# A change to a kernel

A Trainium2 kernel in raw Bass. Each change is traced through the code before it is run; then its result is given, and at the end why.

## The inputs

From the reference program:

~~~python
D_MODEL = 1024
BATCH = 1
SEQ = 256
DEPTH = 1
N_MIXERS = 2
EPS = 1e-6
ATT_Q_HEADS = 16
ATT_KV_HEADS = 4
ATT_GROUP = ATT_Q_HEADS // ATT_KV_HEADS
ATT_HEAD_DIM = 64
WINDOW = 128
ATT_BLOCK = 128
REL_BUCKETS = 32
REL_MAX_DIST = 128
RET_HEADS = 4
RET_QK_DIM = D_MODEL // RET_HEADS
RET_V_DIM = 2 * RET_QK_DIM
RET_CHUNK = 128
ROPE_BASE = 10000.0
FFN_HIDDEN = -(-8 * D_MODEL // (3 * 256)) * 256
DEPTH_2 = 2
GRID_W = 64
CTX_LEN = 256
LN_EPS = 1e-5
HEAD_DIM = 64
N_HEADS_A = D_MODEL // (2 * HEAD_DIM)
V_DIM = 2 * HEAD_DIM
QK_W = N_HEADS_A * 2 * HEAD_DIM
V_W = N_HEADS_A * V_DIM
ATTN_OUT = V_W
ATTN_SCALE = HEAD_DIM ** -0.5
Q_BLOCK = 128
ROPE_AXIS_PAIRS = HEAD_DIM // 4
CHUNK = 128
SGU_GROUPS = 4
SGU_W = D_MODEL // 2
SGU_GC = SGU_W // SGU_GROUPS
AB_IN = 2 * QK_W + V_W + 2 * SGU_W
AB_OUT = ATTN_OUT + SGU_W
AB_SPLITS = [QK_W, 2 * QK_W, 2 * QK_W + V_W, 2 * QK_W + V_W + SGU_W]
POOL_WINDOWS = (2, 4, 8, 16)
N_POOL_GROUPS = len(POOL_WINDOWS)
P_HEADS = 8
def setup_inputs(seed=0):
    out = dict(first_inputs(seed))
    for name, value in second_inputs(seed + 1).items():
        if name != "x":
            out[name + "_2"] = value
    return out
def setup_inputs(seed=0):
    import zlib
    import numpy as np
    out = dict(_drawn_inputs(seed))
    spreads = {}
    factors = {'att_sink': 64.0,
     'mix_norm_pre': 3.535,
     'mix_norm_post': 2.702,
     'ffn_norm_post': 3.246,
     'ada_b_2': 2.995,
     'diff_lam_2': 5.476,
     'diff_norm_g_2': 23.652,
     'sgu_ln_g_2': 22.225,
     'sgu_ln_b_2': 45.488,
     'sgu_b_2': 7.431,
     'pool_scale_2': 4.878}
    for name, (base, spread) in spreads.items():
        noise = np.random.default_rng([zlib.crc32(name.encode()), seed]).standard_normal(out[name].shape)
        drawn = base * np.exp(spread * noise) if base else spread * noise
        out[name] = __import__('jax').numpy.asarray(drawn.astype(out[name].dtype))
    for name, factor in factors.items():
        out[name] = (out[name] * factor).astype(out[name].dtype)
    return out
~~~

## The kernel

This version passes the check below. Parts that the changes do not touch are left out, as marked.

~~~python
from contextlib import ExitStack
import numpy as np
import concourse.bass as bass
from concourse import mybir
F32 = mybir.dt.float32
F32R = mybir.dt.float32r
U32 = mybir.dt.uint32
I32 = mybir.dt.int32
ALU = mybir.AluOpType
ACT = mybir.ActivationFunctionType
X = mybir.AxisListType.X
D = 1024
EPS = 1e-6
LN_EPS = 1e-5
ALPHA = 4.0 ** 0.25
HID = 2816
NEG = -1e30
QKV, WO, FI, FO, IN, AO, END = 0, 6, 10, 32, 43, 59, 65
QKV_ORDER = [0, 1, 4, 5, 2, 3]
WIN_ORDER = [0, 4, 8, 1, 5, 9, 2, 6, 10, 3, 7, 11, 14, 15, 12, 13]
AO_ORDER = [0, 1, 2, 4, 5, 3]
MOD_SLICE = [0, 1, 2, 3, 3, 4, 5, 6, 7, 8]
RING = list(range(2, 11)) + [13, 14, 15]
EARLY = {0: [7, 8, 9, 10], 1: [9, 10, 6, 13]}
class Once:
    def __init__(self, e):
        self.e, self.seen = e, {}
    def wait_ge(self, sem, value):
        if self.seen.get(id(sem), 0) < value:
            self.e.wait_ge(sem, value)
            self.seen[id(sem)] = value
def vada(m):
    return m + 1 + min(max(m - 23, 0), 8)
def quarters(n):
    return 8 if IN <= n < AO and 4 <= WIN_ORDER[n - IN] < 12 else 4
def make_plan():
    plan = []
    P = lambda *t: plan.append(t)
    turn = [0]
    def bank(rot):
        turn[0] += 1
        return rot[turn[0] % len(rot)]
    def ada(*ms):
        for m in ms:
            P("lda", m)
            P("ada", m)
    def gemm(n, *banks):
        for q in range(quarters(n)):
            P("gq", n, q, *banks)
    def split(n):
        P("split", n, 0)
        P("split", n, 1)
    def mod(s, b):
        P("modp", s, b)
        P("mod", s, b)
    def xt(i, c, b):
        P("xp", i, c, b)
        P("xt", i, c, b)
        if c:
            P("xl", i, c - 1)
        if c == 7:
            P("xl", i, c)
    def row(w, h, b):
        if h == 0:
            P("rowv", w)
        else:
            P("rowp", w, h - 1, b)
            P("rowa", w, h - 1, b)
    low, first = (0, 1, 2), (0, 1, 2, 4, 5, 6, 7, 3)
# ... lines 70 to 150 left out
    at = {2 * k: 24 + k for k in range(8)} | {18: 32, 20: 33}
# ... lines 152 to 165 left out
    at = {0: [34], 1: [35], 2: [36], 3: [37], 4: [38], 5: [39], 8: [40, 41], 9: [42]}
# ... lines 167 to 182 left out
    split(IN + 1)
    def products():
        group, rope, pend = 0, 0, None
        for i in range(16):
# ... lines 187 to 207 left out
    mods = {47: 6, 55: 7, 63: 8}
    due = []
    def step(b):
        while due:
            mod(due.pop(), b)
        m = next(steps, None)
        if m is not None:
            ada(m)
            if m in mods:
                due.append(mods[m])
    def turn_head(h, b):
        P("xp", 4, h, b)
        P("xt", 4, h, b)
        P("xl", 4, h)
    def part(i):
        n = AO + i
        for q in range(4):
            P("gq", n, q)
            yield
            if q == 3 and i < 4:
                P("ldw", n + 2)
                split(n + 2)
    def fillers():
        yield from products()
        for i in range(5):
            yield from part(i)
# ... lines 234 to 242 left out
        next(g)
    norms = {(14, 2): 0, (15, 0): 1, (15, 4): 2, (16, 0): 3}
    gates = {(16, 3): 0, (16, 4): 1, (17, 1): 2, (17, 3): 3}
    units = range(16)
    for n in range(18):
        for k in range(5):
            if k == 0:
# ... lines 250 to 274 left out
                    P("dn", n)
                if n > 4 and n % 4 == 1:
                    P("hs2", n // 4 - 1)
            if k == 4 or k == 0 and n % 2:
                step(5 if n < 15 else 2)
            if n in (6, 7, 8) and k == 4:
                row(2, n - 6, 5)
            if (n, k) in norms:
                P("gn", norms[n, k])
            if (n, k) in gates:
                P("gate", gates[n, k], k % 2)
            if (n, k) == (17, 0):
# ... lines 287 to 304 left out
        pass
    high = (4, 5, 6)
    def column(ly, s4, i):
        b = high[(4 * s4 + i) % 3]
        pq, last = ("pq", ly, s4, i, 0, 256), ("pqe", ly, s4, i, 0, 256, b)
        return pq + (0, 4, b), pq + (4, 8, b), last
    def narrow(ly, t, s4, i, b):
        lo, hi = 128 * t, 128 * t + 128
        return ("pq", ly, s4, i, lo, hi, 0, 8, b), ("pqe", ly, s4, i, lo, hi, b)
    def ramp(ly):
        P("tt", ly, 0)
        for i in range(2):
            plan.extend(narrow(ly, 0, 0, i, 4 + i))
        P("rt", ly, 0, 0, 0)
        if ly == 0:
            P("rn", 0, 1)
            P("modp", 9, 1)
        else:
            P("po", 1)
        pieces = [("rt", ly, 0, 0, piece) for piece in range(1, 6)]
        early = 5 if ly else 2
        plan.extend(pieces[:early])
        for i in range(2, 4):
            plan.extend(narrow(ly, 0, 0, i, 2 + i))
        plan.extend(pieces[early:])
        P("rt", ly, 0, 1, 0)
        if ly == 0:
            P("mod", 9, 1)
        for i in range(2):
            plan.extend(narrow(ly, 0, 1, i, 4 + i))
        P("h", ly, 0)
        P("ldq", ly, 6)
        P("ldq", ly, 7)
    def rowsteps(w, b):
        yield [("rowv", w)]
        for q in range(2):
            yield [("rowp", w, q, b)]
            yield [("rowa", w, q, b)]
    def between(ly):
        for t in range(2):
            yield [("x", 2 * (2 * ly) + t)]
        if ly == 0:
            yield [("cols",)]
            for w in (5, 6, 7, 8):
                yield from rowsteps(w, 3)
        else:
            yield from rowsteps(9, 3)
        yield [("ldr", 2 * ly + 1)]
    def behind_peer(t):
        yield [("brn", t)]
        yield from ([], [])
        for half in range(2):
            yield [("btp", t, half)]
            yield [("bte", t, half)]
        yield []
        yield [("x", 2 + t)]
    def pool_in(t, s2, b):
        for q in range(2):
            yield [("pi", t, s2, q, b)]
            yield []
        yield [("pie", t, s2, b)]
    def rest(ly):
        if ly == 0:
            yield [("ldp", 0), ("ldp", 1)]
            yield from behind_peer(0)
            yield from pool_in(0, 0, 4)
        else:
            yield [("frn", 0)]
            yield [("x", 6), ("out", 0)]
    def beside(ly):
        at = [[] for _ in range(256)]
        for head in range(1, 16):
            t, h = divmod(head, 8)
            start, apart = {1: (3, 1), 2: (16, 2)}.get(head, (16 * head - 20, 3))
            if head > 1:
                at[start - (2 if head == 2 else 6)].append(("rt", ly, t, h, 0))
            for piece in range(1, 6):
                at[start + apart * (piece - 1)].append(("rt", ly, t, h, piece))
            if t == 0 and h > 2:
                for q in range(2):
                    one, two, copy = column(ly, h // 2, 2 * (h % 2) + q)
                    at[start - (13 if q else 20)].append(one)
                    at[start - (10 if q else 16)].append(two)
                    at[start - (7 if q else 12)].append(copy)
        if ly:
            at[1].append(("rn", ly, 1))
        at[1 + ly].append(("rnb", ly, 1))
        at[5].append(("tt", ly, 1))
        for i, j in enumerate((8, 10, 12, 14, 17, 20)):
            products, copy = narrow(ly, 1, i // 4, i % 4, 6)
            at[j].append(products)
            at[j + 2].append(copy)
        at[30].append(("h", ly, 1))
# ... lines 398 to 403 left out
    def experts(ly):
        at = beside(ly)
        for m in range(256):
            n = 256 * ly + m
            P("ga", n)
            P("dot", n)
            P("tail", n)
            plan.extend(at[m])
    def go(steps):
        for what in steps:
            plan.extend(what)
    def pool(t):
        for c in range(8):
            P("band", t, c, bank(low))
        for c in range(8):
            P("grp", t, c, bank(low))
    P("rn", 0, 0)
    P("ldq", 0, 0)
    P("ldq", 0, 1)
# ... lines 423 to 432 left out
    for s2 in range(2):
# ... lines 434 to 440 left out
    P("ldk", 1)
    for i in range(2, 6):
        P("ldq", 1, i)
    pool(0)
    P("po", 0)
    P("rn", 1, 0)
    pool(1)
    ramp(1)
    experts(1)
    P("frn", 1)
    P("x", 7)
    P("out", 1)
    return plan
def tenants(plan):
    last, count, where = {}, {}, {}
    rings = {"w": [0, 1, 2, 11, 12], "q": [0, 1], "p": [14, 15, 2, 3, 7, 8]}
    turn = {k: 0 for k in rings}
    used, held, gathers = {k: -1 for k in RING}, {}, 0
    for kind, *a in plan:
        if kind == "ring3":
            rings["w"] = [0, 1, 2]
        if kind == "po":
            used[2] = used[3] = -1
        if kind == "pq" and a[2] == 3 and a[4] == 256 and a[6] == 8:
            for k in [k for k, what in held.items() if what == tuple(a[:2])]:
                held[k] = gathers + 8
        ring = {"ldw": "w", "lda": "w", "ldq": "q", "ldp": "p"}.get(kind)
        if ring is None and kind != "ga":
            continue
        name = (kind, *a)
        if kind == "ga":
            gathers += 1
            free = [k for k in RING if k not in held or isinstance(held[k], int) and held[k] <= gathers]
            k = min(free, key=lambda k: used[k])
            held.pop(k, None)
            used[k] = gathers
        elif kind == "ldq" and 2 <= a[1] < 6:
            k = EARLY[a[0]][a[1] - 2]
            held[k] = (a[0], a[1] // 2)
        else:
            if kind == "ldp" and a[0] < 2:
                ring = "q"
            k = rings[ring][turn[ring] % len(rings[ring])]
            turn[ring] += 1
        own = (k, kind == "ga")
        where[name] = (k, count.get(own, 0), last.get(k))
        count[own] = count.get(own, 0) + 1
        last[k] = name
    return where
class Count:
    def __init__(self):
        self.n = 0
    def up(self):
        self.n += 1
        return self.n
NAME = {"xp": 3, "xt": 3, "mod": 2, "modp": 2, "gq": 3, "evac": 2, "rowp": 3, "rowa": 3, "pi": 4, "pie": 3, "band": 3, "grp": 3,
        "btp": 3, "bte": 3, "pqe": 5, "gate": 2}
class Places:
    def __init__(self, plan):
        self.at, count = {}, {}
        self.bank, self.ev, self.rs, self.rn = {}, {}, {}, {}
# ... lines 502 to 564 left out
    def __call__(self, *name):
        return self.at[name]
    @staticmethod
    def on_dve(kind, t, half):
        return half == 1 and t == (0 if kind == "tt" else 1)
def build(nc, I, out):
    ctx = ExitStack()
    with ctx:
        BASE = 16512
        plan = make_plan()
        nth = Places(plan)
        where = tenants(plan)
        def at(name, kb, shape, dt=F32):
            return nc.alloc_sbuf_tensor_at(name, shape, dt, offset=BASE + int(kb * 1024))
        small_at = [52 * 1024]
        def sb(name, shape, dt=F32):
            n = 4 * int(np.prod(shape[1:]))
            o = small_at[0]
            small_at[0] += (n + 31) // 32 * 32
            assert small_at[0] <= 60 * 1024
            return nc.alloc_sbuf_tensor_at(name, shape, dt, offset=BASE + o)
        def sem(name):
            return ctx.enter_context(nc.semaphore(name))
        XS = at("XS", 0, [128, 2, D])
        H = at("H", 8, [128, 2, D])
        R = [at(f"R{i}", 16 + 4 * i, [128, D]) for i in range(6)]
        CP = at("CP", 40, [128, 912])
        ident, cosT, sinT = CP[:, 0:128], CP[:, 128:384], CP[:, 384:640]
        rotM, iota, flip = CP[:, 640:768], CP[:, 768:784], CP[:, 784:912]
        ACC = at("ACC", 44, [128, 2048])
        junk = at("junk", 60, [128, 1024])[:, :]
        XH, XL = at("XH", 64, [128, 8, 256], F32R), at("XL", 72, [128, 8, 256], F32R)
        WH = [at(f"WH{i}", 104 + 16 * i, [128, 2048], F32R) for i in range(2)]
        WL = [at(f"WL{i}", 112 + 16 * i, [128, 2048], F32R) for i in range(2)]
        XT = at("XT", 204, [128, 3, 256])
        QT, KT, VV = at("QT", 136, [128, 8, 256]), at("KT", 144, [128, 2, 256]), at("VV", 146, [128, 2, 256])
        BE = at("BE", 148, [128, 16, 384])
        Pb = [at(f"P{i}", kb, [128, 2, 256]) for i, kb in enumerate((172, 174, 176, 178, 202))]
        PTb = [at(f"PT{i}", 180 + 2 * i, [128, 4, 128]) for i in range(2)]
        ZB = at("ZB", 184, [128, 5, 16])
        AOH, AOL = at("AOH", 8, [128, 8, 256], F32R), at("AOL", 194, [128, 8, 256], F32R)
        tabk, relb, tabs = at("tabk", 186, [32, 1024]), at("relb", 190, [32, 16]), at("tabs", 191, [16, 512])
        GH, GL = at("GH", 136, [128, 22, 256], F32R), at("GL", 158, [128, 22, 256], F32R)
        SIL = [at(f"SIL{i}", 180 + 2 * i, [128, 512]) for i in range(3)]
        ACX = at("ACX", 190, [128, 2048])
        CH, CL = at("CH", 136, [128, 8, 256], F32R), at("CL", 144, [128, 8, 256], F32R)
        K2, V2, Q2 = at("K2", 152, [128, 8, 512]), at("V2", 168, [128, 4, D]), at("Q2", 184, [128, 8, 256])
        uT, gv = at("uT", 192, [128, 4, 256]), at("gv", 196, [128, 2, 512])
        RO = [at(f"RO{i}", 200 + 2 * i, [128, 512]) for i in range(2)]
        GSH, GSL = at("GSH", 136, [128, 4, 256], F32R), at("GSL", 140, [128, 4, 256], F32R)
        Eb = [at(f"E{i}", 24 + 2 * i, [128, 512]) for i in range(6)]
        aTb = [at(f"AT{i}", 36 + 2 * i, [128, 512]) for i in range(2)]
        OB = [at(f"OB{i}", 60 + 2 * i, [128, 4, 128]) for i in range(2)]
# ... lines 618 to 622 left out
        HT = at("HT", 64, [128, 8, 256])
        PQ, KK = at("PQ", 104, [128, 16, 256]), at("KK", 120, [128, 16, 128])
        SCR = at("SCR", 200, [128, 1280])
        S2, CD, CE, EQ = SCR[:, 0:256], SCR[:, 256:512], SCR[:, 512:768], SCR[:, 768:1280]
        dgb = [at(f"dg{i}", 205 + 0.5 * i, [128, 128]) for i in range(4)]
        Z, mT, m2 = at("Z", 104, [128, 2, D]), at("mT", 144, [128, 8, 256]), at("m2", 152, [128, 8, 256])
        WS = [at(f"W{i}", 80 + 8 * i, [128, 2048]) for i in range(3)] + [
# ... lines 630 to 632 left out
        SM = at("SM", 200, [128, 3, 128])
# ... lines 634 to 636 left out
        CS = sb("CS", [128, 24])
        MC = [sb(f"MC{i}", [128, 48]) for i in range(3)]
        MX = sb("MX", [128, 16])
        G1c, G2c, G2c2 = sb("G1c", [128, 16]), sb("G2c", [128, 8]), sb("G2c2", [128, 16])
        GN, tiny = sb("GN", [128, 1]), sb("tiny", [128, 1])
        SZ = sb("SZ", [128, 16])
        bs, mv = sb("bs", [128, 2, 2, 6]), sb("mv", [128, 2, 2])
        st = sb("st", [128, 64])
        SK = sb("SK", [128, 16])
        TV, TI, TF = sb("TV", [128, 2, 16]), sb("TI", [128, 2, 16], U32), sb("TF", [128, 2, 16])
        BV, BI = sb("BV", [128, 16]), sb("BI", [128, 16], U32)
        BA, BAf, IA = sb("BA", [128, 32], U32), sb("BAf", [128, 32]), sb("IA", [128, 48])
        EI = [sb(f"EI{i}", [128, 128], I32) for i in range(2)]
        GT = [sb(f"GT{i}", [128, 128]) for i in range(2)]
        DOT, CF, CG = sb("DOT", [128, 128]), sb("CF", [128, 128]), sb("CG", [128, 128])
        mg = sb("mg", [128, 2])
        lam = st[:, 16:17]
        PS = ctx.enter_context(nc.psum_tensor("PS", [128, 8, 512], F32))
        tab_d = nc.dram_tensor("rel_tab", [16, 512], F32, kind="Internal")
# ... lines 656 to 661 left out
        def small_src(name):
            a = I[name]
            if name in ("ln_g_2", "ln_b_2"):
                a = a[0, 1:2, :]
            if len(a.shape) == 1:
                return a.rearrange("(a b) -> a b", b=128)
            return a.rearrange("r (a b) -> (r a) b", b=128)
        def spread(src):
            return src.partition_broadcast(128).rearrange("p a n -> p (a n)")
        def yb(t):
            return PS[:, 4 + 2 * t:6 + 2 * t, :].rearrange("p a b -> p (a b)")
        def fb(t):
            return PS[:, 2 * t:2 * t + 2, :].rearrange("p a b -> p (a b)")
        def two(b):
            return PS[:, b, :].rearrange("p (c n) -> p c n", c=2)
        def chunk(x, i, t):
            return x[:, i, t * 128:(t + 1) * 128]
        def heads(ap):
            return ap.rearrange("p (a b) -> p a b", a=8)
# ... lines 681 to 687 left out
        d_gath = {k: sem(f"d_gath{k}") for k in RING}
        g_init, g_an, g_gn8, g_own, g_fold = (sem("g_" + n) for n in ("init", "an", "gn8", "own", "fold"))
        (p_small, p_mod, p_xt, p_bias, p_part, p_y, p_as, p_at, p_ao, p_row, p_rope, p_ds, p_dt, p_do, p_gate, p_tt,
         p_pq, p_rt, p_dg, p_pi, p_band, p_grp, p_po) = (sem("p_" + n) for n in (
             "small", "mod", "xt", "bias", "part", "y", "as", "at", "ao", "row", "rope", "ds", "dt", "do", "gate",
             "tt", "pq", "rt", "dg", "pi", "band", "grp", "po"))
        p_x = sem("p_x")
        (a_cs, a_sq, a_rt, a_nm, a_hi, a_xtm, a_xth, a_ev, a_ff, a_as, a_at, a_ao, a_rv, a_row, a_lam, a_gsq, a_ds,
         a_dt, a_ob, a_tt, a_pq, a_ex, a_ge, a_cg, a_dg, a_pi, a_band, a_grp) = (sem("a_" + n) for n in (
# ... lines 697 to 703 left out
                 "ad", "an", "ao", "gc", "nb", "adh", "add", "ff", "ffl", "s12", "rp", "rope", "lam", "gn", "gm", "gvn",
                 "gb", "gx", "dm", "dn", "hs", "sc", "rb", "rn", "tt", "r7", "sub", "ei", "gt", "h",
                 "x", "cols", "dot"))
        def scores(t, h):
            return 3 - h if t == 0 and h < 2 else 7
        def slot(*name):
            k, n, _ = where[name]
            return WS[k], d_gath[k] if name[0] == "ga" else d_slot[k], 16 * (n + 1)
        def vacated(name):
            kind, *a = name
            if kind == "ldw":
                return v_lo, 2 * a[0] + 2
            if kind == "lda":
                return v_ada, vada(a[0])
            if kind == "ldq":
                return p_pq, nth.last_pq[a[0], a[1] // 2]
            if kind == "ga":
                return p_dg, a[0] + 1
            if a[0] < 4:
                return p_pi, nth("pi", 1, a[0] // 2, a[0] % 2)
            if a[0] < 6:
                return (p_band, 16) if a[0] == 4 else (p_grp, 16)
            return p_po, 1
        def last_in(k):
            return [name for name, place in where.items() if place[0] == k][-1]
        y_free = [vacated(last_in(11)), vacated(last_in(12))]
        ROWS = [(MC[0][:, 16:24], R[0], R[1][:, :], 0.0), (MC[0][:, 40:48], R[1], junk, 0.0),
# ... lines 731 to 734 left out
        XTS = [(H, XH, XL, G1c, MC[0]), (H, XH, XL, G2c, MC[0][:, 24:32]), (XS, XH, XL, G1c, MC[1]),
# ... lines 736 to 749 left out
        def in_kind(n):
            t = WIN_ORDER[n - IN]
            return "q" if t < 4 else "k" if t < 8 else "v" if t < 12 else "u" if t < 14 else "g"
        def slab(w, r0, c0):
            return w[r0:r0 + 512, c0:c0 + 512].rearrange("(k p) n -> p k n", p=128)
        def by_k(ap, k):
            return ap[:, :].rearrange("p (k n) -> p k n", k=k)
        def arena(ly):
            return (p_part, 65) if ly == 0 else (p_po, 1)
        def tt_done(name):
            return nth.tt_a[name], nth.tt_v[name]
        block = ctx.enter_context(nc.Block())
        @block.sync
        def _(e):
            w = Once(e)
            for kind, *a in plan:
# ... lines 766 to 773 left out
                elif kind in ("ldw", "lda", "ldq", "ldp"):
# ... lines 775 to 779 left out
                    if (kind, *a) == ("ldp", 2):
                        w.wait_ge(*slot("ga", 253)[1:])
                    d = WS[k]
                    if kind == "ldw":
# ... lines 784 to 838 left out
                elif kind == "ldk":
                    w.wait_ge(*(arena(0) if a[0] == 0 else (p_rt, 16)))
                    e.dma_start(KK[:, :, :], I["k_keysT"][a[0]].rearrange("c k n -> k c n")).then_inc(d_k, 16)
                elif kind == "out":
# ... lines 843 to 848 left out
        def _(e):
            w = Once(e)
            for kind, *a in plan:
# ... lines 852 to 883 left out
                elif kind == "fold":
                    ly = a[0]
                    w.wait_ge(d_r1, 16 * (2 * ly + 1))
                    w.wait_ge(a_row, 10 if ly == 0 else 18)
                    if ly == 0:
                        w.wait_ge(p_xt, nth("xp", 4, 7))
                    else:
                        w.wait_ge(v_dot, 256)
                    e.tensor_tensor(junk, R[1][:, :], R[2][:, :], ALU.mult).then_inc(g_own, 1)
                    w.wait_ge(g_own, 2 * ly + 1)
# ... lines 894 to 896 left out
                elif kind == "ga":
                    n = a[0]
                    ly, t, j = n // 256, n // 128 % 2, n % 128
                    k, _, before = where["ga", n]
                    w.wait_ge(v_ei, nth("rt", ly, t, j // 16, 5))
                    if before:
                        w.wait_ge(*vacated(before))
# ... lines 904 to 910 left out
        def _(e):
            w = Once(e)
            def act(o, i, f, **kw):
                return e.activation(o, i, f, **kw)
            def sqrt_of(z, n, scale=1.0):
                w.wait_ge(v_ms, n)
                act(z, z, ACT.Sqrt, scale=scale).then_inc(a_rt, 1)
            for kind, *a in plan:
# ... lines 919 to 964 left out
                elif kind == "split":
                    n, i = a
                    d, arrived, count = slot("ldw", n)
                    z = slice(1024 * i, 1024 * i + 1024)
                    w.wait_ge(arrived, count)
                    if n >= 2:
                        w.wait_ge(p_part, n - 1)
# ... lines 972 to 993 left out
                elif kind == "evac":
# ... lines 995 to 1008 left out
                    elif n == 2:
                        act(KT[:, :, :], two(b), ACT.Copy).then_inc(a_ev, 1)
                    elif n == 3:
                        act(VV[:, :, :], two(b), ACT.Copy).then_inc(a_ev, 1)
# ... lines 1013 to 1213 left out
        def _(e):
            w = Once(e)
            own = Count()
            def rstd(z, n, eps, place):
                e.tensor_scalar(z, z, 1.0 / n, eps, ALU.mult, ALU.add).then_inc(v_ms, 1)
                w.wait_ge(a_rt, place)
                e.reciprocal(z, z).then_inc(v_rs, 1)
                w.wait_ge(v_rs, place)
            def res_sum(name, t, y, row):
                e.tensor_tensor(H[:, t, :], y, row[:, :], ALU.mult).then_inc(v_rb, 1)
                w.wait_ge(v_rb, nth.rn[name])
                if name == ("rn", 0, t):
                    w.wait_ge(p_xt, nth("xp", 2, 7))
                e.scalar_tensor_tensor(out=XS[:, t, :], in0=XS[:, t, :], scalar=ALPHA, in1=H[:, t, :],
                                       op0=ALU.mult, op1=ALU.add).then_inc(v_own, 1)
                w.wait_ge(v_own, own.up())
# ... lines 1230 to 1242 left out
            def affine(dst, src, grow, brow):
                e.tensor_tensor(dst, src, grow[:, :], ALU.mult).then_inc(v_own, 1)
                w.wait_ge(v_own, own.up())
                return e.tensor_tensor(dst, dst, brow[:, :], ALU.add)
            def low(dl, z, dh, u):
                w.wait_ge(a_xth, u + 1)
                e.tensor_tensor(dl, z, dh.bitcast(F32), ALU.subtract).then_inc(v_xtl, 1)
            for kind, *a in plan:
# ... lines 1251 to 1526 left out
                elif kind == "hs2":
                    p = a[0]
                    z, sz = st[:, 48 + 4 * (p % 2):52 + 4 * (p % 2)], SZ[:, 4 * p:4 * p + 4]
                    place = nth.rs["hs", p]
                    w.wait_ge(a_rt, place)
                    e.reciprocal(z, z).then_inc(v_rs, 1)
                    w.wait_ge(v_rs, place)
                    e.tensor_tensor(z, z, sz, ALU.mult).then_inc(v_own, 1)
                    w.wait_ge(v_own, own.up())
# ... lines 1536 to 1538 left out
                elif kind == "sc":
                    ly = a[0]
                    M = MC[1 + ly]
# ... lines 1542 to 1564 left out
                elif kind == "brn":
                    t = a[0]
                    w.wait_ge(p_dg, 128 * (t + 1))
                    w.wait_ge(a_row, 12)
                    w.wait_ge(v_x, nth("x", t))
                    res_sum(("brn", t), t, fb(t), R[4])
                    normalize(("brn", t), t)
                elif kind == "frn":
                    t = a[0]
                    w.wait_ge(p_dg, 256 + 128 * (t + 1))
                    w.wait_ge(a_row, 20)
                    w.wait_ge(v_x, nth("x", 4 + t))
                    res_sum(("frn", t), t, fb(t), R[4])
                    normalize(("frn", t), t)
                elif kind in ("tt", "bte"):
                    t = a[1] if kind == "tt" else a[0]
                    for half in range(2) if kind == "tt" else (a[1],):
                        if not nth.on_dve(kind, t, half):
                            continue
                        if kind == "tt":
# ... lines 1585 to 1589 left out
                            else:
                                w.wait_ge(p_pi, 8)
                        else:
                            w.wait_ge(p_tt, nth.tt_p["btp", t, half])
                            scale, bias = G1c, MC[2]
                            w.wait_ge(v_cols, 1)
                            w.wait_ge(p_pq, nth.last_pq[0, 3])
                        for c in range(4 * half, 4 * half + 4):
                            q = e.tensor_scalar(chunk(HT, c, t), PS[:, 2 * t + half, (c % 4) * 128:(c % 4) * 128 + 128],
                                                scale[:, c:c + 1], bias[:, c:c + 1], ALU.mult, ALU.add)
                        q.then_inc(v_tt, 1)
                elif kind == "h":
                    ly, t = a
                    w.wait_ge(v_rn, nth.rn["rn", ly, t])
                    w.wait_ge(g_fold, ly + 1)
                    affine(H[:, t, :], XS[:, t, :], R[2], R[3]).then_inc(v_h, 1)
                elif kind == "x":
                    i = a[0]
                    t, load = i % 2, i // 2 + 1
                    name = [("rn", 0, t), ("brn", t), ("rn", 1, t), ("frn", t)][load - 1]
                    w.wait_ge(v_rn, nth.rn[name])
                    w.wait_ge(d_r5, 16 * load)
                    w.wait_ge(d_r1, 16 * load)
# ... lines 1613 to 1617 left out
                elif kind == "cols":
                    M = MC[2]
# ... lines 1620 to 1626 left out
                elif kind == "rt":
                    ly, t, h, piece = a
                    place = nth("rt", ly, t, h, max(piece, 1))
                    if piece in (1, 2):
                        q = piece - 1
                        s, s2 = PS[:, scores(t, h), q * 128:(q + 1) * 128], S2[:, q * 128:(q + 1) * 128]
                        w.wait_ge(p_rt, nth("rt", ly, t, h, 0))
                        w.wait_ge(*arena(0))
                        e.max(TV[:, q, 0:8], s).then_inc(v_own, 1)
# ... lines 1636 to 1638 left out
                        if q:
                            mr.then_inc(v_r7, 1)
                            w.wait_ge(v_r7, place)
                        else:
                            mr.then_inc(v_own, 1)
                            w.wait_ge(v_own, own.up())
                        e.max(TV[:, q, 8:16], s2).then_inc(v_own, 1)
                        w.wait_ge(v_own, own.up())
                        e.max_index(TI[:, q, 8:16], TV[:, q, 8:16], s2).then_inc(v_own, 1)
                        own.up()
                        if q:
# ... lines 1650 to 1668 left out
                    elif piece == 4:
                        w.wait_ge(v_sub, nth("rt", ly, t, h, 3))
                        e.tensor_scalar(BA[:, 0:16], BI[:, :], 4, None, ALU.logical_shift_right)
                        e.tensor_scalar(BA[:, 16:32], BI[:, :], 15, None, ALU.bitwise_and).then_inc(v_own, 1)
# ... lines 1673 to 1687 left out
                    elif piece == 5:
# ... lines 1689 to 1692 left out
                        e.tensor_copy(EI[t][:, h * 16:(h + 1) * 16], IA[:, 32:48]).then_inc(v_ei, 1)
                        w.wait_ge(a_ex, nth("rt", ly, t, h, 3))
                        g = GT[t][:, h * 16:(h + 1) * 16]
                        e.reciprocal(mg[:, 1:2], mg[:, 0:1]).then_inc(v_own, 1)
                        w.wait_ge(v_own, own.up())
                        e.tensor_scalar(g, g, mg[:, 1:2], None, ALU.mult).then_inc(v_gt, 1)
                elif kind == "dot":
                    n = a[0]
                    ly, t, j = n // 256, n // 128 % 2, n % 128
                    d, arrived, count = slot("ga", n)
                    w.wait_ge(arrived, count)
                    w.wait_ge(v_h, 2 * ly + t + 1)
                    if n:
# ... lines 1706 to 1711 left out
        def _(e):
            w = Once(e)
            free = {b: [] for b in range(8)}
            def take(b):
                for s, n in free[b]:
                    w.wait_ge(s, n)
            def mm3(o, lh, ll, rh, rl, first, last):
                e.matmul(o, lh, rh, start=first, stop=False)
                e.matmul(o, lh, rl, start=False, stop=False)
                return e.matmul(o, ll, rh, start=False, stop=last)
            def turned(i, k):
                w.wait_ge(a_xth, nth.use["xt", i, k])
                w.wait_ge(v_xtl, nth.use["xt", i, k])
            def split_half(n, i):
                w.wait_ge(a_hi, 2 * n + i + 1)
                w.wait_ge(v_lo, 2 * n + i + 1)
            def to_t(n, i, b, q):
                h, l = WH[n % 2], WL[n % 2]
                xh, xl = XTS[i][1:3]
                m = q // 2
                for k in range(4 * (q % 2), 4 * (q % 2) + 4):
                    turned(i, k)
                    split_half(n, k // 4)
                    z = slice(k * 256 + m * 128, k * 256 + m * 128 + 128)
                    p = mm3(PS[:, b, m * 256:(m + 1) * 256], h[:, z], l[:, z], xh[:, k, :], xl[:, k, :], k == 0, k == 7)
                return p
            def to_n(n, i, b, q):
                h, l = WH[n % 2], WL[n % 2]
                xh, xl = XTS[i][1:3]
                t = q // 2
                for k in range(4 * (q % 2), 4 * (q % 2) + 4):
                    turned(i, k)
                    split_half(n, k // 4)
                    z = slice(k * 256, k * 256 + 256)
                    p = mm3(PS[:, b, t * 256:(t + 1) * 256], chunk(xh, k, t), chunk(xl, k, t), h[:, z], l[:, z], k == 0,
                            k == 7)
                return p
# ... lines 1749 to 1765 left out
            def both(xh, xl):
                return lambda i, t: (chunk(xh, i, t), chunk(xl, i, t))
            def xin(i, t):
                if i < 8:
                    turned(4, i)
                    return chunk(XTS[4][1], i, t), chunk(XTS[4][2], i, t)
                w.wait_ge(a_xth, nth.use["gate", i - 8])
                w.wait_ge(v_xtl, nth.use["gate", i - 8])
                return chunk(GSH, i - 8, t), chunk(GSL, i - 8, t)
            for kind, *a in plan:
# ... lines 1776 to 1884 left out
                elif kind == "ao":
                    n = a[0]
                    s2, i, t = units[n]
                    PT = PTb[n % 2]
# ... lines 1889 to 1925 left out
                elif kind == "dt":
                    n = a[0]
                    E = Eb[2 * (n % 3)]
# ... lines 1929 to 1961 left out
                elif kind in ("tt", "btp"):
                    t = a[1] if kind == "tt" else a[0]
                    w.wait_ge(v_rn, nth.rn["rn", *a] if kind == "tt" else nth.rn["brn", t])
                    for half in range(2) if kind == "tt" else (a[1],):
                        b = 2 * t + half
# ... lines 1967 to 1977 left out
                elif kind == "pq":
# ... lines 1979 to 1986 left out
                    for k in range(k0, k1):
                        d, arrived, count = slot("ldq", ly, 2 * s4 + k // 4)
                        w.wait_ge(arrived, count)
                        p = e.matmul(PS[:, b, lo:hi], by_k(d, 4)[:, k % 4, i * 128:(i + 1) * 128], HT[:, k, lo:hi],
                                     start=(k == 0), stop=(k == 7))
                    p.then_inc(p_pq, 1)
                    if k1 == 8:
                        free[b] = [(a_pq, nth("pqe", ly, s4, i, lo))]
                elif kind == "rt" and a[3] == 0:
                    ly, t, h, _ = a
                    w.wait_ge(a_pq, nth.pqe_for[ly, t, h])
                    w.wait_ge(d_k, 16 * (ly + 1))
                    b = scores(t, h)
                    take(b)
                    for q in range(2):
                        c = 2 * h + q
                        p = e.matmul(PS[:, b, q * 128:(q + 1) * 128], chunk(PQ, c, t), KK[:, c, :], start=True, stop=True)
                    p.then_inc(p_rt, 1)
                    free[b] = [(v_r7, nth("rt", ly, t, h, 2))]
                elif kind == "tail":
# ... lines 2007 to 2010 left out
                    for q in range(2):
                        if j == 0:
                            take(2 * t + q)
                        p = e.matmul(PS[:, 2 * t + q, :], dgb[n % 4][:, :], d[:, D + q * 512:D + (q + 1) * 512],
                                     start=(j == 0), stop=(j == 127))
                    p.then_inc(p_dg, 1)
                elif kind == "pi":
                    t, s2, q, b = a
# ... lines 2019 to 2022 left out
                    d, arrived, count = slot("ldp", 2 * s2 + q)
                    w.wait_ge(arrived, count)
                    if q == 0:
                        take(b)
                    for k in range(4):
                        i = 4 * q + k
                        p = e.matmul(PS[:, b, :], chunk(HT, i, t), by_k(d, 4)[:, k, :], start=(i == 0), stop=(i == 7))
                    p.then_inc(p_pi, 1)
                    if q:
                        free[b] = [(a_pi, nth("pie", t, s2))]
                elif kind == "band":
# ... lines 2034 to 2036 left out
                    w.wait_ge(a_pi, 4)
                    w.wait_ge(arrived, count)
                    take(b)
                    for s in range(2):
                        p = e.matmul(PS[:, b, 0:128], Z[:, s, c * 128:(c + 1) * 128],
                                     bd[:, c // 2, s, t * 128:(t + 1) * 128], start=(s == 0), stop=(s == 1))
                    p.then_inc(p_band, 1)
                    free[b] = [(a_band, nth("band", t, c))]
                elif kind == "grp":
# ... lines 2046 to 2048 left out
                    wg = d[:, :].rearrange("p (g k n) -> p g k n", g=4, k=2)
                    w.wait_ge(a_band, nth("band", t, 2 * g + 1))
                    w.wait_ge(arrived, count)
                    take(b)
                    for k in range(2):
                        p = e.matmul(PS[:, b, 0:128], wg[:, g, k, (c % 2) * 128:(c % 2) * 128 + 128],
                                     chunk(mT, 2 * g + k, t), start=(k == 0), stop=(k == 1))
                    p.then_inc(p_grp, 1)
                    free[b] = [(a_grp, nth("grp", t, c))]
                elif kind == "po":
                    t = a[0]
                    for j in range(2):
                        b = 4 + 2 * t + j
                        take(b)
                        for i in range(8):
                            d, arrived, count = slot("ldp", 6 + i // 2)
                            w.wait_ge(arrived, count)
                            w.wait_ge(a_grp, nth("grp", t, i))
                            p = e.matmul(PS[:, b, :], chunk(m2, i, t), by_k(d, 2)[:, i % 2, j * 512:(j + 1) * 512],
                                         start=(i == 0), stop=(i == 7))
                    p.then_inc(p_y if t == 0 else p_po, 1)
def constants():
    f = np.float32
    cp = np.zeros((128, 912), f)
    cp[:, 0:128] = np.eye(128)
    tok = np.arange(256)
    inv = (f(10000.0) ** (-np.arange(16, dtype=f) / f(16))).astype(f)
    ang = np.concatenate([(tok // 64).astype(f)[:, None] * inv, (tok % 64).astype(f)[:, None] * inv], axis=1)
    i = np.arange(128)
    cp[:, 128:384] = np.cos(ang)[:, i % 32].T
    cp[:, 384:640] = np.sin(ang)[:, i % 32].T
    for o in range(128):
        if o % 64 < 32:
            cp[o + 32, 640 + o] = -1.0
        else:
            cp[o - 32, 640 + o] = 1.0
    cp[:, 768:784] = np.arange(16)
    cp[:, 784:912] = np.eye(128)[::-1]
    tab = np.zeros((32, 1024), f)
    steps = (12, 16, 23, 32, 46, 64, 91)
    for r in range(512):
        rel = r - 255
        n = abs(rel)
        if n > 128:
            tab[:, 512 + r] = NEG
            continue
        b = n if n < 8 else 8 + sum(n >= x for x in steps)
        tab[b + (16 if rel > 0 else 0), r] = 1.0
    band = np.zeros((4, 256, 256), np.float64)
    for g, w in enumerate((2, 4, 8, 16)):
        for p in range(256):
            lo, hi = max(p - w // 2, 0), min(p + w - w // 2, 256)
            band[g, lo:hi, p] = 1.0 / (hi - lo)
            band[g, p, p] -= 1.0
    band = band.reshape(4, 2, 128, 256).transpose(2, 0, 1, 3).reshape(128, 2048).astype(f)
    return {"k_cp": cp, "k_tab": tab, "k_band": band}
def tiled(w):
    n = w.shape[1] // 256
    return np.ascontiguousarray(w.reshape(8, 128, n, 256).transpose(2, 1, 0, 3).reshape(n, 128, 2048))
_INS = ["x", "c", "rel_bias", "att_sink", "ada_w", "ada_b", "mix_norm_pre", "mix_norm_post",
# ... lines 2109 to 2111 left out
def kernel(**inputs):
# ... lines 2113 to 2134 left out
    aps = {n: nc.dram_tensor("in_" + n, a.shape, _mybir.dt.from_np(a.dtype), kind="ExternalInput").ap()
           for n, a in arrays.items()}
    out = nc.dram_tensor("out_0", (1, 256, 1024), _mybir.dt.float32, kind="ExternalOutput").ap()
# ... lines 2138 to 2141 left out
~~~

## The check

Each version is built for the chip and then run in the instruction-level simulator with its race detector on. The run must end, and the outputs must be finite and agree with the reference within bounds. A version can fail by a data race, a semaphore race, a deadlock, NaN or inf, wrong values, a read of memory that it has not written, or a refusal by the build. The simulator fills memory that was never written with NaN and refuses most reads of bytes that still belong to an earlier tile.

## Change 1, to the kernel above

~~~diff
--- before.py
+++ after.py
@@ -21,7 +21,7 @@
 AO_ORDER = [0, 1, 2, 4, 5, 3]
 MOD_SLICE = [0, 1, 2, 3, 3, 4, 5, 6, 7, 8]
 RING = list(range(2, 11)) + [13, 14, 15]
-EARLY = {0: [7, 8, 9, 10], 1: [9, 10, 6, 13]}
+EARLY = {0: [7, 8, 9, 10], 1: [6, 13, 14, 15]}
 class Once:
     def __init__(self, e):
         self.e, self.seen = e, {}
@@ -208,8 +208,12 @@
     mods = {47: 6, 55: 7, 63: 8}
     due = []
     def step(b):
-        while due:
-            mod(due.pop(), b)
+        if len(due) > 1:
+            mod(due[0], b)
+            due.clear()
+        elif due:
+            due.append(None)
+            return
         m = next(steps, None)
         if m is not None:
             ada(m)
@@ -243,6 +247,7 @@
         next(g)
     norms = {(14, 2): 0, (15, 0): 1, (15, 4): 2, (16, 0): 3}
     gates = {(16, 3): 0, (16, 4): 1, (17, 1): 2, (17, 3): 3}
+    places = (1, 2, 3, 4, 5, 6, 7, 8, 9, 10, 11, 13)
     units = range(16)
     for n in range(18):
         for k in range(5):
@@ -275,12 +280,12 @@
                     P("dn", n)
                 if n > 4 and n % 4 == 1:
                     P("hs2", n // 4 - 1)
-            if k == 4 or k == 0 and n % 2:
+            if (n, k) in norms:
+                P("gn", norms[n, k])
+            if k == 4 and n != 14 or k == 0 and n in places:
                 step(5 if n < 15 else 2)
             if n in (6, 7, 8) and k == 4:
                 row(2, n - 6, 5)
-            if (n, k) in norms:
-                P("gn", norms[n, k])
             if (n, k) in gates:
                 P("gate", gates[n, k], k % 2)
             if (n, k) == (17, 0):
@@ -305,34 +310,44 @@
         pass
     high = (4, 5, 6)
     def column(ly, s4, i):
-        b = high[(4 * s4 + i) % 3]
+        b = 4 + i % 2
         pq, last = ("pq", ly, s4, i, 0, 256), ("pqe", ly, s4, i, 0, 256, b)
         return pq + (0, 4, b), pq + (4, 8, b), last
     def narrow(ly, t, s4, i, b):
         lo, hi = 128 * t, 128 * t + 128
         return ("pq", ly, s4, i, lo, hi, 0, 8, b), ("pqe", ly, s4, i, lo, hi, b)
     def ramp(ly):
+        pieces = [("rt", ly, 0, 0, piece) for piece in range(1, 6)]
+        if ly == 0:
+            P("modp", 9, 2)
         P("tt", ly, 0)
+        if ly == 0:
+            P("mod", 9, 2)
         for i in range(2):
             plan.extend(narrow(ly, 0, 0, i, 4 + i))
         P("rt", ly, 0, 0, 0)
         if ly == 0:
             P("rn", 0, 1)
-            P("modp", 9, 1)
-        else:
-            P("po", 1)
-        pieces = [("rt", ly, 0, 0, piece) for piece in range(1, 6)]
-        early = 5 if ly else 2
-        plan.extend(pieces[:early])
+            P("rnb", 0, 1)
+        plan.extend(pieces[:2])
         for i in range(2, 4):
             plan.extend(narrow(ly, 0, 0, i, 2 + i))
-        plan.extend(pieces[early:])
         P("rt", ly, 0, 1, 0)
         if ly == 0:
-            P("mod", 9, 1)
-        for i in range(2):
-            plan.extend(narrow(ly, 0, 1, i, 4 + i))
+            P("tt", 0, 1)
+            plan.extend(pieces[2:])
+            for i in range(2):
+                plan.extend(narrow(0, 0, 1, i, 4 + i))
+            for i in range(4):
+                plan.extend(narrow(0, 1, 0, i, 4 + i % 3))
+        else:
+            for c in range(8):
+                P("grp", 1, c, c % 2)
+            P("po", 1)
+            plan.extend(pieces[2:])
         P("h", ly, 0)
+        P("rt", ly, 0, 1, 1)
+        P("rt", ly, 0, 1, 2)
         P("ldq", ly, 6)
         P("ldq", ly, 7)
     def rowsteps(w, b):
@@ -375,23 +390,26 @@
         at = [[] for _ in range(256)]
         for head in range(1, 16):
             t, h = divmod(head, 8)
-            start, apart = {1: (3, 1), 2: (16, 2)}.get(head, (16 * head - 20, 3))
+            start, apart = {1: (-2, 1), 2: (16, 2)}.get(head, (16 * head - 20, 3))
             if head > 1:
-                at[start - (2 if head == 2 else 6)].append(("rt", ly, t, h, 0))
-            for piece in range(1, 6):
+                at[start - (2 if head < 4 else 6)].append(("rt", ly, t, h, 0))
+            for piece in range(3 if head == 1 else 1, 6):
                 at[start + apart * (piece - 1)].append(("rt", ly, t, h, piece))
             if t == 0 and h > 2:
                 for q in range(2):
                     one, two, copy = column(ly, h // 2, 2 * (h % 2) + q)
-                    at[start - (13 if q else 20)].append(one)
-                    at[start - (10 if q else 16)].append(two)
-                    at[start - (7 if q else 12)].append(copy)
+                    late = 3 if head == 3 else 0
+                    at[start - (13 if q else 20) + late].append(one)
+                    at[start - (10 if q else 16) + late].append(two)
+                    at[start - (7 if q else 12) + late].append(copy)
+        columns = {16: (1, 1, 0), 24: (1, 1, 1)}
         if ly:
-            at[1].append(("rn", ly, 1))
-        at[1 + ly].append(("rnb", ly, 1))
-        at[5].append(("tt", ly, 1))
-        for i, j in enumerate((8, 10, 12, 14, 17, 20)):
-            products, copy = narrow(ly, 1, i // 4, i % 4, 6)
+            at[3].append(("rn", 1, 1))
+            at[4].append(("rnb", 1, 1))
+            at[7].append(("tt", 1, 1))
+            columns = {4: (0, 1, 0), 8: (0, 1, 1)} | {14 + 8 * i: (1, i // 4, i % 4) for i in range(6)}
+        for j, (t, s4, i) in columns.items():
+            products, copy = narrow(ly, t, s4, i, 6)
             at[j].append(products)
             at[j + 2].append(copy)
         at[30].append(("h", ly, 1))
@@ -412,11 +430,6 @@
     def go(steps):
         for what in steps:
             plan.extend(what)
-    def pool(t):
-        for c in range(8):
-            P("band", t, c, bank(low))
-        for c in range(8):
-            P("grp", t, c, bank(low))
     P("rn", 0, 0)
     P("ldq", 0, 0)
     P("ldq", 0, 1)
@@ -441,10 +454,14 @@
     P("ldk", 1)
     for i in range(2, 6):
         P("ldq", 1, i)
-    pool(0)
+    for c in range(8):
+        P("band", 0, c, bank(low))
+    for c in range(8):
+        P("grp", 0, c, bank(low))
     P("po", 0)
+    for c in range(8):
+        P("band", 1, c, bank(low))
     P("rn", 1, 0)
-    pool(1)
     ramp(1)
     experts(1)
     P("frn", 1)
@@ -453,15 +470,17 @@
     return plan
 def tenants(plan):
     last, count, where = {}, {}, {}
-    rings = {"w": [0, 1, 2, 11, 12], "q": [0, 1], "p": [14, 15, 2, 3, 7, 8]}
+    rings = {"w": [0, 1, 2, 11, 12], "q": [0, 1], "p": [7, 8, 2, 3, 9, 10]}
     turn = {k: 0 for k in rings}
     used, held, gathers = {k: -1 for k in RING}, {}, 0
-    for kind, *a in plan:
+    final = {(a[0], a[1]): place for place, (kind, *a) in enumerate(plan) if kind == "pq"}
+    for place, (kind, *a) in enumerate(plan):
         if kind == "ring3":
             rings["w"] = [0, 1, 2]
         if kind == "po":
-            used[2] = used[3] = -1
-        if kind == "pq" and a[2] == 3 and a[4] == 256 and a[6] == 8:
+            for rank, k in enumerate((2, 3, 9, 10, 7, 8)):
+                used[k] = rank - 10
+        if kind == "pq" and place == final[tuple(a[:2])]:
             for k in [k for k, what in held.items() if what == tuple(a[:2])]:
                 held[k] = gathers + 8
         ring = {"ldw": "w", "lda": "w", "ldq": "q", "ldp": "p"}.get(kind)
@@ -688,9 +707,9 @@
         d_gath = {k: sem(f"d_gath{k}") for k in RING}
         g_init, g_an, g_gn8, g_own, g_fold = (sem("g_" + n) for n in ("init", "an", "gn8", "own", "fold"))
         (p_small, p_mod, p_xt, p_bias, p_part, p_y, p_as, p_at, p_ao, p_row, p_rope, p_ds, p_dt, p_do, p_gate, p_tt,
-         p_pq, p_rt, p_dg, p_pi, p_band, p_grp, p_po) = (sem("p_" + n) for n in (
+         p_pq, p_rt, p_dg, p_pi, p_band, p_grp, p_po, p_w) = (sem("p_" + n) for n in (
              "small", "mod", "xt", "bias", "part", "y", "as", "at", "ao", "row", "rope", "ds", "dt", "do", "gate",
-             "tt", "pq", "rt", "dg", "pi", "band", "grp", "po"))
+             "tt", "pq", "rt", "dg", "pi", "band", "grp", "po", "w"))
         p_x = sem("p_x")
         (a_cs, a_sq, a_rt, a_nm, a_hi, a_xtm, a_xth, a_ev, a_ff, a_as, a_at, a_ao, a_rv, a_row, a_lam, a_gsq, a_ds,
          a_dt, a_ob, a_tt, a_pq, a_ex, a_ge, a_cg, a_dg, a_pi, a_band, a_grp) = (sem("a_" + n) for n in (
@@ -704,8 +723,8 @@
                  "ad", "an", "ao", "gc", "nb", "adh", "add", "ff", "ffl", "s12", "rp", "rope", "lam", "gn", "gm", "gvn",
                  "gb", "gx", "dm", "dn", "hs", "sc", "rb", "rn", "tt", "r7", "sub", "ei", "gt", "h",
                  "x", "cols", "dot"))
-        def scores(t, h):
-            return 3 - h if t == 0 and h < 2 else 7
+        def scores(ly, t, h):
+            return {(0, 0, 0): 3, (1, 0, 0): 3, (1, 0, 1): 2}.get((ly, t, h), 7)
         def slot(*name):
             k, n, _ = where[name]
             return WS[k], d_gath[k] if name[0] == "ga" else d_slot[k], 16 * (n + 1)
@@ -723,7 +742,7 @@
                 return p_pi, nth("pi", 1, a[0] // 2, a[0] % 2)
             if a[0] < 6:
                 return (p_band, 16) if a[0] == 4 else (p_grp, 16)
-            return p_po, 1
+            return (p_w, a[0] - 5) if a[0] < 9 else (p_po, 1)
         def last_in(k):
             return [name for name, place in where.items() if place[0] == k][-1]
         y_free = [vacated(last_in(11)), vacated(last_in(12))]
@@ -887,6 +906,7 @@
                     w.wait_ge(a_row, 10 if ly == 0 else 18)
                     if ly == 0:
                         w.wait_ge(p_xt, nth("xp", 4, 7))
+                        w.wait_ge(v_rn, nth.rn["rn", 0, 0])
                     else:
                         w.wait_ge(v_dot, 256)
                     e.tensor_tensor(junk, R[1][:, :], R[2][:, :], ALU.mult).then_inc(g_own, 1)
@@ -1629,7 +1649,7 @@
                     place = nth("rt", ly, t, h, max(piece, 1))
                     if piece in (1, 2):
                         q = piece - 1
-                        s, s2 = PS[:, scores(t, h), q * 128:(q + 1) * 128], S2[:, q * 128:(q + 1) * 128]
+                        s, s2 = PS[:, scores(ly, t, h), q * 128:(q + 1) * 128], S2[:, q * 128:(q + 1) * 128]
                         w.wait_ge(p_rt, nth("rt", ly, t, h, 0))
                         w.wait_ge(*arena(0))
                         e.max(TV[:, q, 0:8], s).then_inc(v_own, 1)
@@ -1996,7 +2016,7 @@
                     ly, t, h, _ = a
                     w.wait_ge(a_pq, nth.pqe_for[ly, t, h])
                     w.wait_ge(d_k, 16 * (ly + 1))
-                    b = scores(t, h)
+                    b = scores(ly, t, h)
                     take(b)
                     for q in range(2):
                         c = 2 * h + q
@@ -2057,15 +2077,18 @@
                     free[b] = [(a_grp, nth("grp", t, c))]
                 elif kind == "po":
                     t = a[0]
-                    for j in range(2):
-                        b = 4 + 2 * t + j
-                        take(b)
-                        for i in range(8):
-                            d, arrived, count = slot("ldp", 6 + i // 2)
-                            w.wait_ge(arrived, count)
-                            w.wait_ge(a_grp, nth("grp", t, i))
+                    for i in range(8):
+                        d, arrived, count = slot("ldp", 6 + i // 2)
+                        w.wait_ge(arrived, count)
+                        w.wait_ge(a_grp, nth("grp", t, i))
+                        for j in range(2):
+                            b = 4 + 2 * t + j
+                            if i == 0:
+                                take(b)
                             p = e.matmul(PS[:, b, :], chunk(m2, i, t), by_k(d, 2)[:, i % 2, j * 512:(j + 1) * 512],
                                          start=(i == 0), stop=(i == 7))
+                        if t and i in (1, 3, 5):
+                            p.then_inc(p_w, 1)
                     p.then_inc(p_y if t == 0 else p_po, 1)
 def constants():
     f = np.float32
~~~

### Trace

1. Hunks in order.
- `EARLY[1]` becomes slots 6, 13, 14, 15.
- `step` spends one call on waiting before a `mod`; `places` and the moved `gn` change when `step` runs.
- `column` uses banks 4 and 5. `ramp` moves `mod 9` to bank 2, brings `rnb`, `tt 0 1` and t=1 columns forward in layer 0, and in layer 1 puts `grp 1` (banks 0, 1) and `po 1` inside. Head 1 pieces 1 and 2 move to the ramp.
- `beside` shifts heads 1 to 3, the narrow columns and layer 1's `rn`, `rnb`, `tt`.
- `pool` is unrolled, with `band 1` before `rn 1 0`.
- `tenants`: ring "p" is 7, 8, 2, 3, 9, 10; ranks after `po`; release by `final`.
- New semaphore `p_w`; `scores` takes `ly`; `vacated` uses `p_w`; `fold` gains a `v_rn` wait; `po` loops i outside j.

2. `step` by count. Old calls are 18 + 9 = 27; new calls are 17 + 12 = 29. If the first m is 43, m=47 falls on call 5, call 6 only appends `None`, and call 7 does `mod(due[0])` and m=48. m=63 falls on call 23, call 24 waits, and call 25 does mod 8. Nothing stays in `due`. The start of `steps` is left out. The counts used by `lda` slots follow the plan.

3. Slots of ring "p". `ldp` 0 and 1 use ring "q". Then `ldp` 2→7, 3→8, 4→2, 5→3, 6→9, 7→10, 8→7, 9→8. `ldp 8` waits for `p_pi` through `vacated(("ldp", 2))`. Slots 9 and 10 no longer collide with `EARLY[1]`, which left them. `ldq` 2..5 are held under `(1, 1)` and `(1, 2)`, and `final` releases them at the last `pq` of each group, plus 8 gathers.

4. `po` with i outside. For t=1, `p_w` rises after i=1, 3, 5, each at j=1. `ldp 6` serves i=0, 1, so `p_w>=1` matches `a[0]-5` = 1; 7 gives 2, 8 gives 3, and 9 uses `p_po` 1. The increments sit on matmuls, and the Trainium skill's TensorE page says matmuls complete in program order, so both banks' reads are covered.
Two groups alternate over banks 4+2t and 5+2t. Could `start` of the second clear the first? The PSUM page gives a clear only over the bank of the output, so the two banks are separate.

5. Gathers of layer 1. After `po 1` the order is 2 (`p_band` 16), 3 (`p_grp` 16), 9 (`p_w` 1), 10 (`p_w` 2), 7 (`p_w` 3), 8 (`p_po` 1). Could a later gather land on m2 or mT while `po 1` reads? Some slot addresses are left out, but the GpSimd stream issues the seventh gather only after the sixth waited for `p_po`, so `po 1` has ended.

6. Layer 0 ramp, bank 7. `scores(0,0,1)` is now 7, and `rn 0 1` on VectorE would read y from banks 6 and 7. Is PE's `rt 0 0 1 0` ordered after that read? PE waits for `a_pq` of `pqe_for[0,0,1]`, the copy of column i=3. In the plan `rn 0 1` and `rnb 0 1` stand before the narrow columns i=2, 3. `normalize` increments `v_ms` after the sum and waits for `a_rt`; `sqrt_of` on ScalarE waits for `v_ms`. That square root belongs to `rn` or `rnb`, both earlier in ScalarE's stream than the copy of i=3. The chain is y read, `v_ms`, square root, copy, `a_pq`, PE. ScalarE is strict FIFO by the PSUM page. The ScalarE branch and `normalize` are left out, but this handshake gives the order.

7. Layer 0, banks 2 and 3. `tt 0 1` writes 2 and 3 while `rt 0 0 0` scores sit in 3. `v_rn` alone does not cover pieces 1 and 2, which follow `rn` on VectorE. `rt` sets `free[3] = [(v_r7, ...)]`; the `take` in `tt` is in left-out lines. The old plan ran layer 1's `tt` in banks 0 and 1 directly after `grp` copies there, with only `free` to order them, so the transposes must honour `free`. Piece 2's `v_r7` then closes it.
Bank 2 holds `modp 9` just before; its release goes the same way.

8. Columns in layer 0. t=1 columns 0..3 take banks 4, 5, 6, 4, following `tt 0 1`, which waits for `rn 0 1`; bank 6 is therefore already read. Columns (1,1,0) and (1,1,1) come at m=16 and 24.

9. Layer 1, bank 6. y of t=1 lies in 6 and 7 after `po 1`; `rn 1 1` is at m=3, and the narrow column (0,1,0) writes bank 6 at m=4, before `tt 1 1` at m=7. What orders it? `rn` stands before `dot 260` on VectorE and waits for `v_rb` after reading y. `tail 260` on PE needs the diagonal made from that dot, and precedes the `pq` of m=4. The read is finished. Later banks: columns of head 3 run at 11, 15, 19 (bank 4) and 18, 21, 24 (bank 5), and its products at 26; head 2 has columns copied at 6 and 10 and products at 14. Each precedes its reader.

10. Banks 0 and 1 in layer 1. `tt 1 0` fills them, the narrow products wait for all of its part of HT, then `grp 1` writes `c % 2`. `tail 256` at j=0 does `take(0)`, `take(1)`, which hold the last `a_grp` values. Head 1's scores in bank 2 are read by pieces 1 and 2 before `tt 1 1` can take the bank.

11. SBUF. `band 1` reads Z at 104..112 KiB, where PQ is written later. `band 1` is still before `ramp(1)` on PE, and `pqe` copies wait for later matmuls. mT and m2 (144..160) live until `po 1`; step 5 covers them. S2, TV and TI pass from head 0 to head 1 on VectorE in order: head 0 pieces 3..5 precede head 1 piece 1.

12. Deadlock question: `ldq 1 6` waits for `last_pq[1,0]`, now at m=38 instead of 14, and blocks sync behind it. `h 1 1` at m=30 needs only `rn` and `fold`. `x 4` needs the load of `fold 1`, which is not in `between` (it issues `ldr 3` at its end), so it must come from left-out lines. Columns using `ldq 6` begin at m=56. No cycle is visible. Head 1's pieces 3, 4, 5 run at m=0, 1, 2, well before gather 16 needs `v_ei`.

13. `fold` adds a wait for `rn 0 0`, which stands early and depends on no fold; `h 0 0` follows. No cycle arises.

14. Nothing certain fails. The riskiest new access is the product of `rt 0 0 1 0` into bank 7 beside `rn 0 1`; the `a_pq` wait, through ScalarE's square root, closes it. Residual doubt lies in the left-out release lines of `tt` and the sync queue order. The forecast is a pass.

Verdict before the run: it passes the check (chance of passing: 75 in 100).

### Result

The version passed the check. It also gave the right result on a Trainium2 chip.

## Why change 1 passed

A near version deadlocked:

~~~text
DeadlockException: Deadlock detected!
simulate(): machine quiescent with 54 timeline(s) still parked — deadlock:
  core 0 I-16609: parked on SemWait { wait: SyncWait { sync_type: semaphore, id: 241, ant_name: Some("v_r7"), wait_mode: sem_ge_imm, wait_value: Some(2), wait_reg: None }, receive_overhead_ns: 29 }
  core 0 I-3604: parked on SemWait { wait: SyncWait { sync_type: semaphore, id: 163, ant_name: Some("p_tt"), wait_mode: sem_ge_imm, wait_value: Some(3), wait_reg: None }, receive_overhead_ns: 8 }
~~~

From that version to this one:

~~~diff
--- before.py
+++ after.py
@@ -22,5 +22,5 @@
 MOD_SLICE = [0, 1, 2, 3, 3, 4, 5, 6, 7, 8]
 RING = list(range(2, 11)) + [13, 14, 15]
-EARLY = {0: [7, 8, 9, 10], 1: [9, 10, 6, 13]}
+EARLY = {0: [7, 8, 9, 10], 1: [6, 13, 14, 15]}
 class Once:
     def __init__(self, e):
@@ -343,5 +343,5 @@
         else:
             for c in range(8):
-                P("grp", 1, c, bank(low))
+                P("grp", 1, c, c % 2)
             P("po", 1)
             plan.extend(pieces[2:])
@@ -471,5 +471,5 @@
 def tenants(plan):
     last, count, where = {}, {}, {}
-    rings = {"w": [0, 1, 2, 11, 12], "q": [0, 1], "p": [14, 15, 2, 3, 7, 8]}
+    rings = {"w": [0, 1, 2, 11, 12], "q": [0, 1], "p": [7, 8, 2, 3, 9, 10]}
     turn = {k: 0 for k in rings}
     used, held, gathers = {k: -1 for k in RING}, {}, 0
@@ -479,5 +479,5 @@
             rings["w"] = [0, 1, 2]
         if kind == "po":
-            for rank, k in enumerate((2, 3, 7, 8, 14, 15)):
+            for rank, k in enumerate((2, 3, 9, 10, 7, 8)):
                 used[k] = rank - 10
         if kind == "pq" and place == final[tuple(a[:2])]:
@@ -724,6 +724,6 @@
                  "gb", "gx", "dm", "dn", "hs", "sc", "rb", "rn", "tt", "r7", "sub", "ei", "gt", "h",
                  "x", "cols", "dot"))
-        def scores(t, h):
-            return 3 - h if t == 0 and h < 2 else 7
+        def scores(ly, t, h):
+            return {(0, 0, 0): 3, (1, 0, 0): 3, (1, 0, 1): 2}.get((ly, t, h), 7)
         def slot(*name):
             k, n, _ = where[name]
@@ -1650,5 +1650,5 @@
                     if piece in (1, 2):
                         q = piece - 1
-                        s, s2 = PS[:, scores(t, h), q * 128:(q + 1) * 128], S2[:, q * 128:(q + 1) * 128]
+                        s, s2 = PS[:, scores(ly, t, h), q * 128:(q + 1) * 128], S2[:, q * 128:(q + 1) * 128]
                         w.wait_ge(p_rt, nth("rt", ly, t, h, 0))
                         w.wait_ge(*arena(0))
@@ -2017,5 +2017,5 @@
                     w.wait_ge(a_pq, nth.pqe_for[ly, t, h])
                     w.wait_ge(d_k, 16 * (ly + 1))
-                    b = scores(t, h)
+                    b = scores(ly, t, h)
                     take(b)
                     for q in range(2):
~~~

The easiest place to break is layer 0's ramp. There `P("rt", ly, 0, 1, 0)` comes before `P("tt", 0, 1)`, while head 1's pieces 1 and 2 come after `pieces[2:]`. The transposes use `b = 2 * t + half`, banks 2 and 3. The line that keeps it right is `scores(ly, t, h)`, which gives (0, 0, 1) bank 7.

The near version's `3 - h` gave bank 2. There `free[b] = [(v_r7, ...)]` makes TensorE's `tt 0 1` wait for head 1's piece 2: the message's `v_r7` >= 2. ScalarE, whose turn at `tt 0 1` comes first, waits for `p_tt` >= 3, the first half after the two of `tt 0 0`. VectorE needs `w.wait_ge(a_ex, ...)` in head 0's piece 5, behind that ScalarE step, before it can reach head 1's piece 2. That closes the cycle. The VectorE link is likely; the message prints only the other two.

Bank 3 is safe because `plan.extend(pieces[:2])` precedes `tt 0 1`. Layer 1 may keep bank 2: `grp 1`, which stands between head 1's scores and its pieces 1 and 2 in the ramp, now uses `c % 2`, banks 0 and 1, where `bank(low)` could give bank 2; and `tt 1 1` is at m=7, after those pieces.

The rule comes from the code: each engine follows plan order, so a bank's release must not lie behind work that waits for its next user.

The trace in hindsight. The forecast was right. Step 1 misreads two details, without effect on the verdict: `po 1` was already inside the old `ramp`, and head 2 keeps its place in `beside`. Steps 6 and 7 decided it: bank 7 for `rt 0 0 1 0` is ordered behind `rn 0 1`, and bank 3 is released by `v_r7` from pieces that precede `tt 0 1`. The trace asked about races there, but not why head 1's scores had to leave bank 2; step 12's deadlock search covered only the `ldq` queue and head 1's late pieces, so the cycle through `v_r7`, `p_tt` and `a_ex` was left unexamined. Steps 2, 6, 7 and 12 leaned on left-out lines: the start of `steps`, ScalarE's square root, the `take` in `tt`, and the load of `fold 1`. The pass settles those doubts for this build, and the chip gave the right result.

To carry over. When a bank's next writer moves earlier in a shared plan, find the step that frees the bank and check that no engine must first pass work queued behind that writer; do this for each layer's order separately.
